# A change to a kernel

A Trainium2 kernel in raw Bass. Each change is traced through the code before it is run; then its result is given, and at the end why.

## The inputs

From the reference program:

~~~python
D_MODEL = 1024
BATCH = 1
SEQ = 256
DEPTH = 2
DEC_BATCH = 8
DEC_SEQ = 16
PAST_LEN = 512
CHUNK = 64
QBLK = 128
N_MIXERS = 2
N_MLA = (DEPTH + 1) // 2
N_RET = DEPTH // 2
MLA_HEADS = D_MODEL // 128
QK_NOPE = 128
QK_ROPE = 64
V_HEAD = 128
Q_LORA = 3 * D_MODEL // 8
KV_LORA = D_MODEL // 4
MLA_SCALE = (QK_NOPE + QK_ROPE) ** -0.5
RET_HEADS = 4
RET_DK = D_MODEL // RET_HEADS
RET_DV = 2 * D_MODEL // RET_HEADS
FFN_DIM = 256 * ((8 * D_MODEL // 3 + 255) // 256)
EPS = 1e-6
ROPE_THETA = 10000.0
kernel_name = 'mla_retention_macaron_stream_step'
_drawn_inputs = setup_inputs
def setup_inputs(seed: int = 0) -> dict:
    key = jax.random.key(seed)
    ks = iter(jax.random.split(key, 40))
    D, F = D_MODEL, FFN_DIM
    def nrm(shape, scale=1.0):
        return jax.random.normal(next(ks), shape, jnp.float32) * scale
    def gain(shape):
        return 1.0 + 0.01 * jax.random.normal(next(ks), shape, jnp.float32)
    return {
        'x_prompt': nrm((BATCH, SEQ, D)),
        'x_sample': nrm((DEC_BATCH, DEC_SEQ, D)),
        'cache_ckv': nrm((N_MLA, DEC_BATCH, PAST_LEN, KV_LORA)),
        'cache_kpe': nrm((N_MLA, DEC_BATCH, PAST_LEN, QK_ROPE)),
        'state_ret': nrm((N_RET, DEC_BATCH, RET_HEADS, RET_DK, RET_DV)),
        'norm_ffn1': gain((DEPTH, D)),
        'w_ffn1_gate': nrm((DEPTH, D, F), D ** -0.5),
        'w_ffn1_up': nrm((DEPTH, D, F), D ** -0.5),
        'w_ffn1_down': nrm((DEPTH, F, D), F ** -0.5),
        'norm_mix': gain((DEPTH, D)),
        'w_dq': nrm((N_MLA, D, Q_LORA), D ** -0.5),
        'q_norm': gain((N_MLA, Q_LORA)),
        'w_uq': nrm((N_MLA, Q_LORA, MLA_HEADS * (QK_NOPE + QK_ROPE)), Q_LORA ** -0.5),
        'w_dkv': nrm((N_MLA, D, KV_LORA + QK_ROPE), D ** -0.5),
        'kv_norm': gain((N_MLA, KV_LORA)),
        'w_uk': nrm((N_MLA, KV_LORA, MLA_HEADS, QK_NOPE), KV_LORA ** -0.5),
        'w_uv': nrm((N_MLA, KV_LORA, MLA_HEADS, V_HEAD), KV_LORA ** -0.5),
        'w_o_mla': nrm((N_MLA, MLA_HEADS * V_HEAD, D), (MLA_HEADS * V_HEAD) ** -0.5),
        'w_ret_in': nrm((N_RET, D, 2 * RET_HEADS * RET_DK + 2 * RET_HEADS * RET_DV), D ** -0.5),
        'ret_gn': gain((N_RET, RET_HEADS * RET_DV)),
        'w_ret_out': nrm((N_RET, RET_HEADS * RET_DV, D), (RET_HEADS * RET_DV) ** -0.5),
        'norm_ffn2': gain((DEPTH, D)),
        'w_ffn2_gate': nrm((DEPTH, D, F), D ** -0.5),
        'w_ffn2_up': nrm((DEPTH, D, F), D ** -0.5),
        'w_ffn2_down': nrm((DEPTH, F, D), F ** -0.5),
        'norm_final': gain((D,)),
    }
def setup_inputs(seed=0):
    import zlib
    import numpy as np
    out = dict(_drawn_inputs(seed))
    spreads = {}
    factors = {'norm_ffn1': 6.905,
     'norm_mix': 3.635,
     'q_norm': 8.0,
     'kv_norm': 5.83,
     'ret_gn': 64.0,
     'norm_ffn2': 21.911,
     'norm_final': 31.365}
    for name, (base, spread) in spreads.items():
        noise = np.random.default_rng([zlib.crc32(name.encode()), seed]).standard_normal(out[name].shape)
        drawn = base * np.exp(spread * noise) if base else spread * noise
        out[name] = jnp.asarray(drawn.astype(out[name].dtype))
    for name, factor in factors.items():
        out[name] = (out[name] * factor).astype(out[name].dtype)
    return out
~~~

## The kernel

This version passes the check below. Parts that the changes do not touch are left out, as marked.

~~~python
import math
from contextlib import ExitStack
import concourse.bass as bass
import numpy as np
from concourse import mybir
from concourse.alu_op_type import AluOpType as ALU
F32 = mybir.dt.float32
F32R = mybir.dt.float32r
ACT = mybir.ActivationFunctionType
AX = mybir.AxisListType
P = 128
D_MODEL, SEQ, DEPTH, DEC_BATCH, DEC_SEQ, PAST_LEN = 1024, 256, 2, 8, 16, 512
CHUNK, QBLK = 64, 128
MLA_HEADS, NOPE, ROPE, Q_LORA, KV_LORA = D_MODEL // 128, 128, 64, 3 * D_MODEL // 8, D_MODEL // 4
MLA_SCALE = (NOPE + ROPE) ** -0.5
RET_HEADS = 4
RET_DK, RET_DV = D_MODEL // RET_HEADS, 2 * D_MODEL // RET_HEADS
FFN_DIM = 256 * ((8 * D_MODEL // 3 + 255) // 256)
EPS = 1e-6
ROPE_THETA = 10000.0
T = SEQ + DEC_BATCH * DEC_SEQ
TT = T // P
KD = D_MODEL // P
KF = FFN_DIM // P
KQ = Q_LORA // P
KV = KV_LORA // P
# ... lines 27 to 33 left out
KV_GAIN = Q_GAIN + KQ
RET_GAIN = KV_GAIN + KV
NG = RET_GAIN + RET_HEADS * RET_DV // P
N_NORMS = 3 * DEPTH + 1
STORES = 3 * TT
def stream_kernel(nc, a, out):
    ctx = ExitStack()
    with ctx:
        def sb(name, shape, dt=F32, where=ctx):
            return where.enter_context(nc.sbuf_tensor(name, shape, dt))
# ... lines 44 to 49 left out
        def sem(name):
            if name not in sems:
                sems[name] = ctx.enter_context(nc.semaphore(name))
            return sems[name]
        X = sb("X", [P, KD, T])
        XH = sb("XH", [P, KD, T], F32R)
        XL = sb("XL", [P, KD, T], F32R)
        RAW = sb("RAW", [P, 2, SLOT])
        WH = sb("WH", [P, 2, SLOT], F32R)
        WL = sb("WL", [P, 2, SLOT], F32R)
        gains = sb("gains", [P, NG])
        ident = sb("ident", [P, P])
        ones = sb("ones", [P, P])
        rsb = sb("rsb", [P, T + TT])
# ... lines 64 to 67 left out
        bank = [ctx.enter_context(nc.psum_tensor(f"bank{i}", [P, 512], F32)) for i in range(8)]
        gate_ps, up_ps, down_ps, norm_ps, misc_ps = bank[0:2], bank[2:4], bank[4:6], bank[6], bank[7]
# ... lines 70 to 72 left out
            gs = sb("gs", [P, 2, T], F32, r)
# ... lines 74 to 82 left out
        hi_done, lo_done, multiplied = sem("hi_done"), sem("lo_done"), sem("multiplied")
# ... lines 84 to 108 left out
        def product(pe, ps, w, k, xh, xl, first, last):
            wh, wl = w(WH, k), w(WL, k)
            pe.matmul(ps, wh, xh, start=first, stop=False)
            pe.matmul(ps, wh, xl, start=False, stop=False)
            return pe.matmul(ps, wl, xh, start=False, stop=last)
# ... lines 114 to 196 left out
                self.gate_done, self.scaled = sem("gate_done"), sem("gate_scaled")
# ... lines 198 to 200 left out
            def slot(self, c):
                return c % 2
# ... lines 203 to 356 left out
                sp.dma_start(dst, ytok[:, t, :]).then_inc(sem("stored"), 16)
# ... lines 358 to 404 left out
        class Mla:
# ... lines 406 to 409 left out
            def look_act(self, act, q):
                c = self.c0 + q + 2
                if self.widths[q + 2]:
                    split_hi(act, c, c % 2, c // 2, self.widths[q + 2])
            def look_dve(self, dve, q):
                if self.widths[q + 2]:
                    split_lo(dve, self.c0 + q + 2, (self.c0 + q) % 2, self.widths[q + 2])
# ... lines 417 to 450 left out
                                sp.dma_start(dst, tok[:, t, lo:hi]).then_inc(sem("stored"), 16)
# ... lines 452 to 584 left out
                def turn(h):
                    pe.wait_ge(sem("m_pr"), 2 * (h + 1))
                    if h < 2:
                        pe.wait_ge(sem("m_tok"), TT)
                    if h >= 2:
                        pe.wait_ge(sem("m_prT"), h - 1)
                    for i in range(SC // P):
                        mm = pe.transpose(down_ps[h % 2][:, i * P:(i + 1) * P], pr[:, h % 2, i * P:(i + 1) * P], ident[:, :])
                    mm.then_inc(sem("m_prTurned"), 1)
# ... lines 594 to 655 left out
                def turn(b):
                    pe.wait_ge(sem("m_ps"), b + 1)
                    if b == 0:
                        pe.wait_ge(sem("m_ol"), MLA_HEADS)
                    if b >= 1:
                        pe.wait_ge(sem("m_psT"), 2 * b)
                    for k in range(NC + 1):
                        ps = down_ps[1][:, k * P:(k + 1) * P] if k < NC else norm_ps[:, 0:P]
                        mm = pe.transpose(ps, ps_[:, b % 2, k * P:(k + 1) * P], ident[:, :])
                    mm.then_inc(sem("m_psTurned"), 1)
# ... lines 666 to 692 left out
            def act(self, act):
# ... lines 694 to 714 left out
                for i in range(MLA_HEADS + 3):
# ... lines 716 to 725 left out
                    if 0 <= h < MLA_HEADS:
# ... lines 727 to 730 left out
                        for blk in range(NP):
                            n = (blk + 1) * QBLK
                            act.activation(pr[:, h % 2, at:at + n], up_ps[h % 2][:, at:at + n], ACT.Exp,
                                           bias=stat[:, h % 2, 2 + blk:3 + blk], scale=MLA_SCALE,
                                           accum_out=stat[:, h % 2, 4 + blk:5 + blk]).then_inc(sem("m_exp"), 1)
# ... lines 736 to 748 left out
                for i in range(DEC_BATCH + 3):
# ... lines 750 to 757 left out
                    if 0 <= b < DEC_BATCH:
                        act.wait_ge(sem("m_snegmax"), b + 1)
                        act.wait_ge(sem("m_zero"), b + 1)
                        act.activation(ps_[:, b % 2, PAST], up_ps[1][:, :], ACT.Exp, bias=stat[:, b % 2, 2:3], scale=MLA_SCALE,
                                       accum_out=stat[:, b % 2, 4:5]).then_inc(sem("m_sexp"), 1)
                        at = PAST_LEN + b * DEC_SEQ
                        act.activation(ps_[:, b % 2, at:at + DEC_SEQ], down_ps[0][:, 0:DEC_SEQ], ACT.Exp,
                                       bias=stat[:, b % 2, 2:3], scale=MLA_SCALE,
                                       accum_out=stat[:, b % 2, 5:6]).then_inc(sem("m_sexp"), 1)
# ... lines 767 to 779 left out
                act.wait_ge(sem("stored"), 16 * 2 * TT)
# ... lines 781 to 784 left out
            def dve(self, dve):
                c0 = self.c0
# ... lines 787 to 819 left out
                for g in range(4):
                    q = 3 + g
                    for part in range(3):
                        dve.wait_ge(*((multiplied, c0 + q + 1) if part == 2 else (sem("m_part0"), 3 + 2 * g + part + 1)))
                        dst = qn[:, 2 * g + part, :] if part < 2 else pe_raw[:, :]
# ... lines 825 to 834 left out
                for i in range(MLA_HEADS + 3):
# ... lines 836 to 841 left out
                    if 0 <= h < MLA_HEADS:
                        dve.wait_ge(sem("m_scores"), h + 1)
                        at = 0
# ... lines 845 to 855 left out
                        at = 0
# ... lines 857 to 861 left out
                for i in range(DEC_BATCH + 3):
                    b = i
                    if b < DEC_BATCH:
# ... lines 865 to 867 left out
                        dve.tensor_copy(kt[0:ROPE, b % 2, KV, :], up_ps[0][0:ROPE, :]).then_inc(sem("m_kt_dve"), 1)
# ... lines 869 to 875 left out
                    if 0 <= b < DEC_BATCH:
                        st = stat[:, b % 2, :]
                        dve.wait_ge(sem("m_sscores"), b + 1)
                        dve.tensor_reduce(st[:, 0:1], up_ps[1][:, :], AX.X, ALU.max).then_inc(sem("m_smax"), 1)
                        dve.tensor_reduce(st[:, 1:2], down_ps[0][:, 0:DEC_SEQ], AX.X, ALU.max).then_inc(sem("m_smax"), 1)
                        dve.wait_ge(sem("m_smax"), 3 * b + 2)
                        dve.tensor_tensor(st[:, 3:4], st[:, 0:1], st[:, 1:2], ALU.max).then_inc(sem("m_smax"), 1)
                        dve.wait_ge(sem("m_smax"), 3 * b + 3)
                        dve.tensor_scalar(st[:, 2:3], st[:, 3:4], -MLA_SCALE, None, ALU.mult).then_inc(sem("m_snegmax"), 1)
                        dve.wait_ge(sem("m_sexp"), 2 * (b + 1))
                        dve.tensor_tensor(st[:, 6:7], st[:, 4:5], st[:, 5:6], ALU.add).then_inc(sem("m_sinv"), 1)
                        dve.wait_ge(sem("m_sinv"), 2 * b + 1)
                        dve.reciprocal(st[:, 7:8], st[:, 6:7]).then_inc(sem("m_sinv"), 1)
                        dve.wait_ge(sem("m_sinv"), 2 * b + 2)
                        dve.tensor_scalar(ps_[:, b % 2, :], ps_[:, b % 2, :], st[:, 7:8], None, ALU.mult).then_inc(sem("m_ps"), 1)
                for i in range(2):
                    dve.wait_ge(sem("m_oh"), MLA_HEADS + i + 1)
                    dve.tensor_tensor(XL[:, 4 * i:4 * i + 4, SEQ:T], down_ps[i][:, :].rearrange("p (h n) -> p h n", h=4),
                                      XH[:, 4 * i:4 * i + 4, SEQ:T].bitcast(F32), ALU.subtract).then_inc(sem("m_ol"), 1)
                for g in range(KD // 2):
                    for part in range(2):
                        m = 2 * g + part
                        dve.wait_ge(*((multiplied, c0 + 7 + g + 1) if part else (sem("m_o_part0"), g + 1)))
# ... lines 899 to 901 left out
                dve.wait_ge(sem("stored"), 16 * 2 * TT)
# ... lines 903 to 905 left out
            def pool(self, pool):
                pool.wait_ge(multiplied, self.c0)
# ... lines 908 to 911 left out
                for name, src, n, total, ready in (("q", cq, KQ, acc_q, 0), ("kv", ckv, KV, acc_kv, KQ)):
                    for t in range(n):
# ... lines 914 to 916 left out
                        dst = sq[:, 0, :] if t else total[:, :]
                        pool.tensor_tensor(dst, src[:, t, :], src[:, t, :], ALU.mult)\
                            .then_inc(sem(f"m_sq_{name}" if t else f"m_acc_{name}"), 1)
                        if t:
                            pool.wait_ge(sem(f"m_sq_{name}"), t)
                            pool.tensor_tensor(total[:, :], total[:, :], sq[:, 0, :], ALU.add).then_inc(sem(f"m_acc_{name}"), 1)
                pool.wait_ge(sem("m_rope"), 3 + 3 * 4)
                pool.tensor_copy(qps[:, :, :, :], qp[:, :, SEQ:T].rearrange("p h (b q) -> p b h q", b=DEC_BATCH))\
                    .then_inc(sem("m_qps"), 1)
                for b in range(DEC_BATCH):
                    if b == 0:
                        pool.wait_ge(sem("m_prT"), MLA_HEADS)
                        pool.wait_ge(sem("m_ol"), MLA_HEADS)
                    if b >= 2:
                        pool.wait_ge(sem("m_psTurned"), b - 1)
# ... lines 932 to 938 stand in the diff
        with ExitStack() as r:
            rtab = sb("rtab", [P, 2, T], F32, r)
            rturn = sb("rturn", [P, 2, T], F32, r)
            hc = sb("hc", [P, HC], F32, r)
            rot4 = sb("rot4", [P, 4, T], F32, r)
            qT = sb("qT", [P, D, T], F32, r)
            kT = sb("kT", [P, D, T], F32, r)
            kz = sb("kz", [P, 4, RET_DK], F32, r)
            vt = sb("vt", [P, TT, HV], F32, r)
# ... lines 948 to 956 stand in the diff
            zf = sb("zf", [P, 2, T], F32, r)
            zh = sb("zh", [P, E, T], F32R, r)
# ... lines 959 to 969 stand in the diff
            def look_dve(self, dve, h, q):
                split_lo(dve, self.c0 + q + 2 + self.PER * h, (self.c0 + q) % 2, SLOT)
            def sp(self, sp):
                win = a["w_ret_in"][0].rearrange("(k p) n -> p k n", p=P)
                wout = a["w_ret_out"][0].rearrange("(k p) n -> p k n", p=P)
                first, second = (0, KD * P), (KD * P, 2 * KD * P)
                k0, v0 = RET_HEADS * RET_DK, 2 * RET_HEADS * RET_DK
                g0 = v0 + RET_HEADS * HV
                def chunk(h, q, pieces):
# ... lines 979 to 997 stand in the diff
                    for j in range(2):
                        chunk(h, 4 + j, tiles(h * HV + (g0 + j * 2 * P)))
# ... lines 1000 to 1021 stand in the diff
            def pe(self, pe):
                pe.wait_ge(sem("xl"), KD * (self.s + 1))
                norm_sum_pe(pe, self.s)
                with pe.Fori(0, RET_HEADS) as h:
                    self.pe_head(pe, h)
            def pe_head(self, pe, h):
                c = self.c0 + self.PER * h
                def slot(q):
                    return (self.c0 + q) % 2
                def columns(q, banks, free=None):
                    pe.wait_ge(lo_done, c + (q + 1))
                    if free:
                        pe.wait_ge(*free)
                    for part, ps in enumerate(banks):
                        for k in range(KD):
                            mm = product(pe, ps[:, 0:T], lambda W, k: W[:, slot(q), (part * KD + k) * P:(part * KD + k + 1) * P],
                                         k, XH[:, k, :], XL[:, k, :], k == 0, k == KD - 1)
                        mm.then_inc(multiplied if part else sem("r_part"), 1)
                def values(q, banks, free=None):
                    pe.wait_ge(lo_done, c + (q + 1))
                    if free:
                        pe.wait_ge(*free)
                    for t, ps in enumerate(banks):
                        for k in range(KD):
                            wh, wl = WH[:, slot(q), k * 2 * P:(k + 1) * 2 * P], WL[:, slot(q), k * 2 * P:(k + 1) * 2 * P]
                            xh, xl = XH[:, k, t * P:(t + 1) * P], XL[:, k, t * P:(t + 1) * P]
                            pe.matmul(ps[:, 0:2 * P], xh, wh, start=(k == 0), stop=False)
# ... lines 1049 to 1125 stand in the diff
                for m in range(KD):
                    norm_tile_act(act, self.s + 1, m, gain(KD * (self.s + 1) + m), self.x_base)
                norm_root_act(act, self.s + 1)
            def act_head(self, act, h):
# ... lines 1130 to 1170 stand in the diff
                    dve.wait_ge(self.stored[i], 16)
                    ins = dve.tensor_tensor(rturn[:, i, :], rtab[:, i, :], rsb[:, 0:T], ALU.mult)
                    ins.then_inc(sem("r_rturn"), 1)
                dve.wait_ge(sem("r_rturn"), 2)
                dve.tensor_copy(rst[:, 2, 3:4], ones[:, 0:1]).then_inc(self.x_done, 1)
                with dve.Fori(0, RET_HEADS) as h:
                    self.dve_head(dve, h)
                for m in range(KD):
                    norm_tile_dve(dve, self.s + 1, m, gain(KD * (self.s + 1) + m))
                norm_root_dve(dve, self.s + 1)
            def dve_head(self, dve, h):
                c = self.c0 + self.PER * h
                cos, sin = rturn[:, 0, :], rturn[:, 1, :]
                for i in range(2):
# ... lines 1185 to 1260 stand in the diff
                        pool.tensor_tensor(dst[:, 1, :], rot4[:, 1, :], rot4[:, 3, :], ALU.add).then_inc(sem("r_T"), 1)
                        if i == 0:
# ... lines 1263 to 1272 stand in the diff
        c_last = c_ret + Retention.PER * RET_HEADS
        whole, half = (SLOT, SLOT), (0, 0)
        phases = [Ffn(0, 0, 1, 0, 0, whole), Mla(1, c_mla, whole), Ffn(1, 0, 2, 2, c_mla + Mla.N_CHUNKS, whole),
                  Ffn(2, 1, 1, 3, c_mla + Mla.N_CHUNKS + C, whole), Retention(4, c_ret), Ffn(3, 1, 2, 5, c_last, half)]
        block = ctx.enter_context(nc.Block())
        @block.sync
# ... lines 1279 to 1286 stand in the diff
                if isinstance(ph, Retention):
                    ph.sp_end(sp)
            sp.wait_ge(sem("stored"), 16 * STORES)
        @block.gpsimd
        def _(pool):
            start_pool(pool)
            norm_sums_pool(pool, 0)
            for ph in phases:
# ... lines 1295 to 1313 left out
def constants():
# ... lines 1315 to 1320 left out
    turn, half = np.zeros((P, P), f), ROPE // 2
# ... lines 1322 to 1325 left out
    cos, sin = angles(ROPE)
    mla = np.concatenate([turn, np.tile(cos, (4, 1)), np.tile(sin, (4, 1))], axis=1)
    lg = np.log(f(1.0) - f(2.0) ** (-5.0 - np.arange(RET_HEADS, dtype=f))).astype(f).astype(np.float64)
    scale = RET_DK ** -0.5
# ... lines 1330 to 1364 left out
~~~

## The check

Each version is built for the chip and then run in the instruction-level simulator with its race detector on. The run must end, and the outputs must be finite and agree with the reference within bounds. A version can fail by a data race, a semaphore race, a deadlock, NaN or inf, wrong values, a read of memory that it has not written, or a refusal by the build. The simulator fills memory that was never written with NaN and refuses most reads of bytes that still belong to an earlier tile.

## Change 1, to the kernel above

~~~diff
--- before.py
+++ after.py
@@ -932,7 +932,9 @@
                     pool.memset(ps_[:, b % 2, NEW], 0.0).then_inc(sem("m_zero"), 1)
                 norm_sums_pool(pool, self.s + 1)
         HV, E, D = RET_DV, RET_DV // P, RET_DK // P
-        ST_SLOTS = 4
+        PAIR = 2 * DEC_SEQ
+        PAIRS = DEC_BATCH // 2
+        N_NEW = D * (DEC_BATCH + 1)
         HC = 4 * P + P + 8
         DECAY, XI, ZETA = slice(0, 4 * P), slice(4 * P, 5 * P), 5 * P
         G16 = ZETA + 4
@@ -948,9 +950,9 @@
             gt = sb("gt", [P, 2, T], F32, r)
             sg = sb("sg", [P, E, T], F32, r)
             at_ = sb("at_", [P, 4 * P], F32, r)
-            qz = sb("qz", [P, D, DEC_BATCH * (P + DEC_SEQ)], F32, r)
-            st = sb("st", [P, ST_SLOTS, D, HV], F32, r)
-            ns = sb("ns", [P, 2, D, HV], F32, r)
+            qz = sb("qz", [P, D, DEC_BATCH * PAIR], F32, r)
+            st = sb("st", [P, DEC_BATCH, D, HV], F32, r)
+            mark = sb("mark", [P, 5], F32, r)
             nsp = sb("nsp", [P, D, HV], F32, r)
             on = sb("on", [P, TT, HV], F32, r)
             rst = sb("rst", [P, 3, 4], F32, r)
@@ -959,11 +961,20 @@
             zl = sb("zl", [P, E, T], F32R, r)
         class Retention:
             PER = 8
-            STORES = (16 * (DEC_BATCH // 2 + 1), 16 * (DEC_BATCH // 2))
+            STORES = (16 * PAIRS, 16 * (PAIRS + 1))
             def __init__(self, s, c0):
                 self.s, self.c0 = s, c0
                 self.stored = (sem("r_stored0"), sem("r_stored1"))
+                self.st_in = (sem("r_st_in0"), sem("r_st_in1"))
                 self.x_base = 1 + KD * (RET_HEADS - 1)
+            Q_BANKS, K_BANKS = (bank[1], bank[7]), (bank[2], bank[3])
+            V_BANKS = ((bank[0], bank[4], bank[5]), (bank[6], bank[1], bank[7]))
+            TURNED_K, SCORES = (bank[2], bank[2], bank[3]), bank[4]
+            O_BANKS = (bank[5], bank[6], bank[7])
+            G_BANKS = (bank[0], bank[1], bank[0], bank[1])
+            NEW_BANKS = (bank[2:6] * 3) + [bank[2], bank[3], bank[4], bank[6], bank[7], bank[1]]
+            TURNED_O = (bank[6], bank[7], bank[0], bank[5])
+            OUT_BANKS = (bank[0], bank[5], bank[2], bank[3], bank[4], bank[6], bank[0], bank[5])
             def look_act(self, act, h, q):
                 c, s = self.c0 + q + 2, (self.c0 + q) % 2
                 split_hi(act, c + self.PER * h, s, c // 2 + self.PER // 2 * h, SLOT)
@@ -979,19 +990,9 @@
                     load(sp, self.c0 + q + self.PER * h, (self.c0 + q) % 2, pieces)
                 def tiles(col):
                     return [(first, win[:, :, bass.ds(col, P)]), (second, win[:, :, bass.ds(col + P, P)])]
-                def head_of(x, h):
-                    return x.rearrange("h (d p) e -> p (h d) e", p=P)[:, bass.ds(h * D, D), :]
-                def state(src, b):
-                    sp.dma_start(st[:, b % ST_SLOTS, :, :], src).then_inc(sem(f"r_st_in{b % ST_SLOTS}"), 16)
                 with sp.Fori(0, RET_HEADS) as h:
                     chunk(h, 0, tiles(h * RET_DK))
                     chunk(h, 1, tiles(h * RET_DK + k0))
-                    tables = a["c_ret"][:, bass.ds(h * HC, HC)]
-                    old = [head_of(a["state_ret"][0, b], h) for b in range(DEC_BATCH)]
-                    sp.wait_ge(self.x_done, KD * h + 1)
-                    sp.dma_start(hc[:, :], tables).then_inc(sem("r_hc_in"), 16)
-                    for b in range(ST_SLOTS):
-                        state(old[b], b)
                     for j in range(2):
                         w = win[:, :, bass.ds(h * HV + (v0 + j * 2 * P), 2 * P)]
                         chunk(h, 2 + j, [(first, w[:, 0:KD // 2, :]), (second, w[:, KD // 2:KD, :])])
@@ -1000,22 +1001,9 @@
                     for j in range(2):
                         w = wout[:, :, j * 4 * P:(j + 1) * 4 * P]
                         chunk(h, 6 + j, [(first, w[:, bass.ds(h * E, E // 2), :]), (second, w[:, bass.ds(h * E + E // 2, E // 2), :])])
-                    dst = head_of(out["new_state_prompt"][0, 0], h)
-                    new = [head_of(out["new_state_sample"][0, b], h) for b in range(DEC_BATCH)]
-                    sp.wait_ge(sem("r_ns"), 18 * h + 2)
-                    sp.dma_start(dst, nsp[:, :, :]).then_inc(self.stored[0], 16)
-                    for b in range(DEC_BATCH):
-                        sp.wait_ge(sem("r_ns"), 18 * h + (2 + 2 * (b + 1)))
-                        sp.dma_start(new[b], ns[:, b % 2, :, :]).then_inc(self.stored[b % 2], 16)
-                        if b + ST_SLOTS < DEC_BATCH:
-                            state(old[b + ST_SLOTS], b + ST_SLOTS)
             @property
             def x_done(self):
                 return sem(f"x_ready{self.s + 1}")
-            def sp_start(self, sp):
-                sp.wait_ge(multiplied, self.c0)
-                for i in range(2):
-                    sp.dma_start(rtab[:, i, :], a["c_rtab"][:, i * T:(i + 1) * T]).then_inc(self.stored[i], 16)
             def sp_end(self, sp):
                 for i in range(2):
                     sp.wait_ge(self.stored[i], self.STORES[i] * RET_HEADS + 16)
@@ -1049,77 +1037,104 @@
                             pe.matmul(ps[:, 0:2 * P], xh, wl, start=False, stop=False)
                             mm = pe.matmul(ps[:, 0:2 * P], xl, wh, start=False, stop=(k == KD - 1))
                         mm.then_inc(multiplied if t == TT - 1 else sem("r_part"), 1)
+                columns(0, self.Q_BANKS)
                 pe.wait_ge(self.x_done, KD * h + 1)
-                columns(0, (gate_ps[0], up_ps[0]))
-                columns(1, (gate_ps[1], up_ps[1]))
-                values(2, (down_ps[0], down_ps[1], norm_ps))
-                values(3, (gate_ps[0], up_ps[0], misc_ps), (sem("r_rot"), 8 * h + 4))
-                columns(4, (gate_ps[1], up_ps[1]), (sem("r_rot"), 8 * h + 8))
-                columns(5, (down_ps[0], down_ps[1]), (sem("r_v"), 6 * h + 3))
+                columns(1, self.K_BANKS)
+                values(2, self.V_BANKS[0])
+                values(3, self.V_BANKS[1], (sem("r_rot"), 8 * h + 4))
                 pe.wait_ge(sem("r_T"), 4 * h + 4)
-                pe.wait_ge(sem("r_v"), 6 * h + 6)
-                for t in range(TT):
-                    ps = (norm_ps, norm_ps, misc_ps)[t]
+                for t, ps in enumerate(self.TURNED_K):
                     for d in range(D):
                         at = (t % 2 * D + d) * P
                         mm = pe.transpose(ps[:, at:at + P], kT[:, d, t * P:(t + 1) * P], ident[:, :])
                 mm.then_inc(sem("r_k_turned"), 1)
+                pe.wait_ge(sem("r_v"), 6 * h + 2)
                 for at, ks, qs in ((0, slice(0, P), slice(0, SEQ)), (2 * P, slice(P, SEQ), slice(P, SEQ)),
                                    (3 * P, slice(SEQ, T), slice(SEQ, T))):
                     n = qs.stop - qs.start
                     for d in range(D):
-                        mm = pe.matmul(gate_ps[0][:, at:at + n], kT[:, d, ks], qT[:, d, qs], start=(d == 0), stop=(d == D - 1))
+                        mm = pe.matmul(self.SCORES[:, at:at + n], kT[:, d, ks], qT[:, d, qs], start=(d == 0), stop=(d == D - 1))
                 mm.then_inc(sem("r_scores"), 1)
+                o0, o1, os = self.O_BANKS
+                pe.wait_ge(sem("r_v"), 6 * h + 6)
+                pe.wait_ge(sem("r_qz"), D * h + D)
+                for odd in range(2):
+                    pe.wait_ge(self.st_in[odd], 16 * PAIRS * h + 16 * PAIRS)
+                    for d in range(D):
+                        for j in range(PAIRS):
+                            b = 2 * j + odd
+                            pe.matmul(os[j * PAIR:(j + 1) * PAIR, :], qz[:, d, b * PAIR:(b + 1) * PAIR], st[:, b, d, :],
+                                      start=(odd == 0 and d == 0), stop=False)
                 pe.wait_ge(sem("r_at"), h + 1)
-                pe.matmul(up_ps[0][:, :], at_[:, 0:P], vt[:, 0, :], start=True, stop=True)
-                pe.wait_ge(sem("r_gt"), 4 * h + 4)
-                pe.matmul(gate_ps[1][:, :], at_[:, P:2 * P], vt[:, 0, :], start=True, stop=False)
-                pe.matmul(gate_ps[1][:, :], at_[:, 2 * P:3 * P], vt[:, 1, :], start=False, stop=True).then_inc(sem("r_o"), 1)
-                ring = (norm_ps, misc_ps, down_ps[0])
-                pe.wait_ge(sem("r_kz"), 4 * h + 4)
+                pe.matmul(os[:, :], at_[:, 3 * P:4 * P], vt[:, 2, :], start=False, stop=True)
+                pe.matmul(o0[:, :], at_[:, 0:P], vt[:, 0, :], start=True, stop=True)
+                pe.matmul(o1[:, :], at_[:, P:2 * P], vt[:, 0, :], start=True, stop=False)
+                pe.matmul(o1[:, :], at_[:, 2 * P:3 * P], vt[:, 1, :], start=False, stop=True).then_inc(sem("r_o"), 1)
+                def new_states(part):
+                    odd, d = part // D, part % D
+                    if part == 0:
+                        pe.wait_ge(sem("r_kz"), 4 * h + 4)
+                        pe.wait_ge(sem("r_on"), TT * h + 1)
+                    for j in range(PAIRS):
+                        n = PAIRS * part + j
+                        if part:
+                            pe.wait_ge(sem("r_ns"), N_NEW * h + (n - PAIRS + 1))
+                        if part == 3 and j == 3:
+                            pe.wait_ge(sem("r_z"), E * h + 1)
+                        rows = slice(j * PAIR, (j + 1) * PAIR)
+                        pe.matmul(self.NEW_BANKS[n][:, :], kz[rows, 2 + odd, d * P:(d + 1) * P], vt[rows, 2, :],
+                                  start=True, stop=True).then_inc(sem("r_new"), 1)
+                def gate(n):
+                    q, part = 4 + n // 2, n % 2
+                    if part == 0:
+                        pe.wait_ge(lo_done, c + (q + 1))
+                    if n >= 2:
+                        pe.wait_ge(sem("r_gt"), E * h + (n - 1))
+                    for k in range(KD):
+                        mm = product(pe, self.G_BANKS[n][:, 0:T], lambda W, k: W[:, slot(q), (part * KD + k) * P:(part * KD + k + 1) * P],
+                                     k, XH[:, k, :], XL[:, k, :], k == 0, k == KD - 1)
+                    mm.then_inc(multiplied if part else sem("r_part"), 1)
+                def turn(e):
+                    for t in range(TT):
+                        mm = pe.transpose(self.TURNED_O[e][:, t * P:(t + 1) * P], on[:, t, e * P:(e + 1) * P], ident[:, :])
+                    mm.then_inc(sem("r_o_turned"), 1)
+                for n in range(3):
+                    gate(n)
+                    new_states(n)
+                pe.wait_ge(sem("r_on"), TT * h + TT)
+                turn(0)
+                turn(1)
+                gate(3)
+                pe.wait_ge(sem("r_gt"), E * h + 3)
+                turn(2)
+                pe.wait_ge(sem("r_ns"), N_NEW * h + 3 * PAIRS)
+                turn(3)
+                new_states(3)
                 for d in range(D):
+                    if d == 0:
+                        pe.wait_ge(sem("r_z"), E * h + 2)
+                    else:
+                        pe.wait_ge(sem("r_gt"), E * h + E)
                     for t in range(2):
-                        mm = pe.matmul(ring[d][:, :], kz[:, t, d * P:(d + 1) * P], vt[:, t, :], start=(t == 0), stop=(t == 1))
+                        mm = pe.matmul(self.NEW_BANKS[4 * PAIRS + d][:, :], kz[:, t, d * P:(d + 1) * P], vt[:, t, :],
+                                       start=(t == 0), stop=(t == 1))
                     mm.then_inc(sem("r_new"), 1)
-                so = down_ps[1]
-                pe.matmul(so[:, :], at_[:, 3 * P:4 * P], vt[:, 2, :], start=True, stop=False)
-                pe.wait_ge(sem("r_qz"), 2 * h + 2)
-                for b in range(DEC_BATCH):
-                    pe.wait_ge(sem(f"r_st_in{b % ST_SLOTS}"), 16 * (DEC_BATCH // ST_SLOTS) * h + 16 * (b // ST_SLOTS + 1))
-                    for d in range(D):
-                        mm = pe.matmul(so[:, :], qz[:, d, b * P:(b + 1) * P], st[:, b % ST_SLOTS, d, :], start=False,
-                                       stop=(b == DEC_BATCH - 1 and d == D - 1))
-                    if b == DEC_BATCH - 1:
-                        mm.then_inc(sem("r_o"), 1)
-                    rows = slice(b // 2 * 2 * DEC_SEQ, (b // 2 + 1) * 2 * DEC_SEQ)
-                    for d in range(D):
-                        j = 2 + 2 * b + d
-                        if j >= 3:
-                            pe.wait_ge(sem("r_ns"), 18 * h + (j - 2))
-                        pe.matmul(ring[j % 3][:, :], kz[rows, 2 + b % 2, d * P:(d + 1) * P], vt[rows, 2, :],
-                                  start=True, stop=True).then_inc(sem("r_new"), 1)
-                    if b == DEC_BATCH // 2:
-                        self.pe_turn(pe, h, (0, 1))
-                self.pe_turn(pe, h, (2,))
-                for q in (6, 7):
-                    pe.wait_ge(lo_done, c + (q + 1))
-                    banks = (norm_ps, misc_ps, down_ps[0], down_ps[1]) if q == 6 else (gate_ps[0], up_ps[0], gate_ps[1], up_ps[1])
-                    if q == 6:
-                        pe.wait_ge(sem("r_ns"), 18 * h + 18)
-                    for m, ps in enumerate(banks):
-                        for k in range(E):
-                            if q == 6 and m == 0:
-                                pe.wait_ge(sem("r_zl"), E * h + (k + 1))
-                            mm = product(pe, ps[:, 0:T], lambda W, k: W[:, slot(q), (4 * k + m) * P:(4 * k + m + 1) * P],
-                                         k, zh[:, k, :], zl[:, k, :], k == 0, k == E - 1)
-                        mm.then_inc(multiplied if m == 3 else sem("r_out"), 1)
-            def pe_turn(self, pe, h, ts):
-                pe.wait_ge(sem("r_on"), 3 * h + (ts[-1] + 1))
-                for e, ps in enumerate((gate_ps[0], up_ps[0], gate_ps[1], up_ps[1])):
-                    for t in ts:
-                        mm = pe.transpose(ps[:, t * P:(t + 1) * P], on[:, t, e * P:(e + 1) * P], ident[:, :])
-                    if ts[-1] == TT - 1:
-                        mm.then_inc(sem("r_o_turned"), 1)
+                for m, ps in enumerate(self.OUT_BANKS):
+                    q = 6 + m // 4
+                    if m % 4 == 0:
+                        pe.wait_ge(lo_done, c + (q + 1))
+                    if m == 0:
+                        pe.wait_ge(sem("r_z"), E * h + 3)
+                    if m == 2:
+                        pe.wait_ge(sem("r_ns"), N_NEW * h + N_NEW)
+                    if m >= 6:
+                        pe.wait_ge(self.x_done, KD * h + (m - 6 + 2))
+                    for k in range(E):
+                        if m == 0:
+                            pe.wait_ge(sem("r_zl"), E * h + (k + 1))
+                        mm = product(pe, ps[:, 0:T], lambda W, k: W[:, slot(q), (4 * k + m % 4) * P:(4 * k + m % 4 + 1) * P],
+                                     k, zh[:, k, :], zl[:, k, :], k == 0, k == E - 1)
+                    mm.then_inc(multiplied if m % 4 == 3 else sem("r_out"), 1)
             def act(self, act):
                 with act.Fori(0, RET_HEADS) as h:
                     self.act_head(act, h)
@@ -1130,41 +1145,48 @@
                 c = self.c0 + self.PER * h
                 self.look_act(act, h, 0)
                 self.look_act(act, h, 1)
-                for j in range(2):
-                    for t, ps in enumerate((down_ps[0], down_ps[1], norm_ps) if j == 0 else (gate_ps[0], up_ps[0], misc_ps)):
+                def value_tiles(j):
+                    for t, ps in enumerate(self.V_BANKS[j]):
                         if t < TT - 1:
                             act.wait_ge(sem("r_part"), 8 * h + (2 + 2 * j + t + 1))
                         else:
                             act.wait_ge(multiplied, c + (2 + j + 1))
                         act.activation(vt[:, t, j * 2 * P:(j + 1) * 2 * P], ps[:, 0:2 * P], ACT.Copy,
                                        scale=rsb[:, T + t:T + t + 1]).then_inc(sem("r_v"), 1)
-                    self.look_act(act, h, 2 + j)
-                for e in range(E):
+                def silu(e):
                     act.wait_ge(sem("r_gt"), E * h + (e + 1))
                     act.activation(sg[:, e, :], gt[:, e % 2, :], ACT.Silu).then_inc(sem("r_sg"), 1)
-                    if e % 2:
-                        self.look_act(act, h, 4 + e // 2)
+                def z_hi(e):
+                    act.wait_ge(sem("r_z"), E * h + (e + 1))
+                    act.activation(zh[:, e, :], zf[:, e % 2, :], ACT.Copy).then_inc(sem("r_zh"), 1)
+                value_tiles(0)
+                self.look_act(act, h, 2)
+                value_tiles(1)
                 act.wait_ge(sem("r_hc_in"), 16 * h + 16)
                 act.wait_ge(sem("r_k_turned"), h + 1)
-                for i, src in enumerate((norm_ps[:, 0:RET_DK], norm_ps[:, RET_DK:2 * RET_DK], misc_ps[:, 0:RET_DK], misc_ps[:, 0:RET_DK])):
+                t0, t1, ts = (ps[:, at:at + RET_DK] for ps, at in zip(self.TURNED_K, (0, RET_DK, 0)))
+                for i, src in enumerate((t0, t1, ts, ts)):
                     act.activation(kz[:, i, :], src, ACT.Copy, scale=hc[:, ZETA + i:ZETA + i + 1]).then_inc(sem("r_kz"), 1)
-                def normalise(ts, o, v):
-                    banks = (up_ps[0], gate_ps[1], down_ps[1])
-                    act.wait_ge(sem("r_o"), 2 * h + o)
-                    for t in ts:
-                        act.activation(on[:, t, :], banks[t][:, :], ACT.Square, accum_out=rst[:, 0, t:t + 1]).then_inc(sem("r_sq"), 1)
-                    act.wait_ge(sem("r_var"), 4 * h + v)
-                    act.activation(rst[:, 2, ts[0]:ts[-1] + 1], rst[:, 1, ts[0]:ts[-1] + 1], ACT.Sqrt).then_inc(sem("r_root"), 1)
-                    act.wait_ge(sem("r_root"), 2 * h + o)
-                    for t in ts:
-                        act.activation(on[:, t, :], banks[t][:, :], ACT.Copy, scale=rst[:, 2, t:t + 1]).then_inc(sem("r_on"), 1)
-                normalise((0, 1), 1, 2)
-                normalise((2,), 2, 4)
-                for e in range(E):
-                    act.wait_ge(sem("r_z"), E * h + (e + 1))
-                    act.activation(zh[:, e, :], zf[:, e % 2, :], ACT.Copy).then_inc(sem("r_zh"), 1)
-                self.look_act(act, h, 6)
-                self.look_act(act, h, 7)
+                self.look_act(act, h, 3)
+                act.wait_ge(sem("r_o"), h + 1)
+                for t in range(TT):
+                    act.activation(on[:, t, :], self.O_BANKS[t][:, :], ACT.Square, accum_out=rst[:, 0, t:t + 1]).then_inc(sem("r_sq"), 1)
+                act.wait_ge(sem("r_var"), 2 * h + 2)
+                act.activation(rst[:, 2, 0:TT], rst[:, 1, 0:TT], ACT.Sqrt).then_inc(sem("r_root"), 1)
+                act.wait_ge(sem("r_root"), h + 1)
+                for t in range(TT):
+                    act.activation(on[:, t, :], self.O_BANKS[t][:, :], ACT.Copy, scale=rst[:, 2, t:t + 1]).then_inc(sem("r_on"), 1)
+                silu(0)
+                silu(1)
+                self.look_act(act, h, 4)
+                silu(2)
+                z_hi(0)
+                z_hi(1)
+                silu(3)
+                z_hi(2)
+                z_hi(3)
+                for q in (5, 6, 7):
+                    self.look_act(act, h, q)
             def dve(self, dve):
                 dve.wait_ge(sem("rs"), self.s + 1)
                 for i in range(2):
@@ -1185,76 +1207,95 @@
                     dve.wait_ge(sem("r_part"), 8 * h + (i + 1))
                     if i:
                         dve.wait_ge(sem("r_T"), 4 * h + 2)
-                    dve.tensor_tensor(rot4[:, 0, :], gate_ps[i][:, 0:T], cos, ALU.mult).then_inc(sem("r_rot"), 1)
-                    dve.tensor_tensor(rot4[:, 1, :], gate_ps[i][:, 0:T], sin, ALU.mult).then_inc(sem("r_rot"), 1)
+                    x1, x2 = (self.Q_BANKS, self.K_BANKS)[i]
+                    dve.tensor_tensor(rot4[:, 0, :], x1[:, 0:T], cos, ALU.mult).then_inc(sem("r_rot"), 1)
+                    dve.tensor_tensor(rot4[:, 1, :], x1[:, 0:T], sin, ALU.mult).then_inc(sem("r_rot"), 1)
                     dve.wait_ge(multiplied, c + (i + 1))
-                    dve.tensor_tensor(rot4[:, 2, :], up_ps[i][:, 0:T], sin, ALU.mult).then_inc(sem("r_rot"), 1)
-                    dve.tensor_tensor(rot4[:, 3, :], up_ps[i][:, 0:T], cos, ALU.mult).then_inc(sem("r_rot"), 1)
+                    dve.tensor_tensor(rot4[:, 2, :], x2[:, 0:T], sin, ALU.mult).then_inc(sem("r_rot"), 1)
+                    dve.tensor_tensor(rot4[:, 3, :], x2[:, 0:T], cos, ALU.mult).then_inc(sem("r_rot"), 1)
                     self.look_dve(dve, h, i)
                 self.look_dve(dve, h, 2)
+                dve.wait_ge(sem("r_hc_in"), 16 * h + 16)
+                dve.wait_ge(sem("r_scores"), h + 1)
+                dve.tensor_tensor(at_[:, :], self.SCORES[:, :], hc[:, DECAY], ALU.mult).then_inc(sem("r_at"), 1)
                 self.look_dve(dve, h, 3)
-                for e in range(E):
+                dve.wait_ge(sem("r_sq"), TT * h + TT)
+                dve.tensor_scalar(rst[:, 1, 0:TT], rst[:, 0, 0:TT], 1.0 / HV, EPS, ALU.mult, ALU.add).then_inc(sem("r_var"), 1)
+                dve.wait_ge(sem("r_var"), 2 * h + 1)
+                dve.reciprocal(rst[:, 1, 0:TT], rst[:, 1, 0:TT]).then_inc(sem("r_var"), 1)
+                def gate(e):
                     if e % 2:
                         dve.wait_ge(multiplied, c + (4 + e // 2 + 1))
                     else:
                         dve.wait_ge(sem("r_part"), 8 * h + (6 + e // 2 + 1))
                     if e >= 2:
                         dve.wait_ge(sem("r_sg"), E * h + (e - 1))
-                    ps = (gate_ps[1], up_ps[1], down_ps[0], down_ps[1])[e]
-                    dve.tensor_tensor(gt[:, e % 2, :], ps[:, 0:T], rsb[:, 0:T], ALU.mult).then_inc(sem("r_gt"), 1)
-                    if e % 2:
-                        self.look_dve(dve, h, 4 + e // 2)
-                dve.wait_ge(sem("r_hc_in"), 16 * h + 16)
-                dve.wait_ge(sem("r_scores"), h + 1)
-                dve.tensor_tensor(at_[:, :], gate_ps[0][:, :], hc[:, DECAY], ALU.mult).then_inc(sem("r_at"), 1)
-                def variance(t0, t1, v):
-                    dve.wait_ge(sem("r_sq"), 3 * h + t1)
-                    dve.tensor_scalar(rst[:, 1, t0:t1], rst[:, 0, t0:t1], 1.0 / HV, EPS, ALU.mult, ALU.add).then_inc(sem("r_var"), 1)
-                    dve.wait_ge(sem("r_var"), 4 * h + v)
-                    dve.reciprocal(rst[:, 1, t0:t1], rst[:, 1, t0:t1]).then_inc(sem("r_var"), 1)
-                variance(0, 2, 1)
-                ring = (norm_ps, misc_ps, down_ps[0])
-                for j in range(18):
-                    dve.wait_ge(sem("r_new"), 18 * h + (j + 1))
-                    if j < 2:
-                        if j == 0:
-                            dve.wait_ge(self.stored[0], self.STORES[0] * h + 16)
-                        dve.tensor_copy(nsp[:, j, :], ring[j][:, :]).then_inc(sem("r_ns"), 1)
-                        continue
-                    b, d = j // 2 - 1, j % 2
-                    if b >= 1 and d == 0:
-                        dve.wait_ge(self.stored[b % 2], self.STORES[b % 2] * h + 16 * (b // 2 + (2, 1)[b % 2]))
-                    dve.scalar_tensor_tensor(ns[:, b % 2, d, :], st[:, b % ST_SLOTS, d, :], hc[:, G16:G16 + 1], ring[j % 3][:, :],
-                                             ALU.mult, ALU.add).then_inc(sem("r_ns"), 1)
-                variance(2, 3, 3)
-                for e in range(E):
+                    dve.tensor_tensor(gt[:, e % 2, :], self.G_BANKS[e][:, 0:T], rsb[:, 0:T], ALU.mult).then_inc(sem("r_gt"), 1)
+                def new_states(part):
+                    odd, d = part // D, part % D
+                    for j in range(PAIRS):
+                        n = PAIRS * part + j
+                        dve.wait_ge(sem("r_new"), N_NEW * h + (n + 1))
+                        old = st[:, 2 * j + odd, d, :]
+                        dve.scalar_tensor_tensor(old, old, hc[:, G16:G16 + 1], self.NEW_BANKS[n][:, :],
+                                                 ALU.mult, ALU.add).then_inc(sem("r_ns"), 1)
+                def z(e):
                     dve.wait_ge(sem("r_o_turned"), E * h + (e + 1))
+                    dve.wait_ge(sem("r_sg"), E * h + (e + 1))
                     if e >= 2:
                         dve.wait_ge(sem("r_zl"), E * h + (e - 1))
-                    ps = (gate_ps[0], up_ps[0], gate_ps[1], up_ps[1])[e]
-                    dve.scalar_tensor_tensor(zf[:, e % 2, :], ps[:, 0:T], gains[:, bass.ds(E * h + (RET_GAIN + e), 1)], sg[:, e, :],
-                                             ALU.mult, ALU.mult).then_inc(sem("r_z"), 1)
-                    if e >= 1:
-                        self.dve_zl(dve, h, e - 1)
-                self.dve_zl(dve, h, E - 1)
-                for q in (6, 7):
-                    banks = (norm_ps, misc_ps, down_ps[0], down_ps[1]) if q == 6 else (gate_ps[0], up_ps[0], gate_ps[1], up_ps[1])
-                    for m, ps in enumerate(banks):
-                        if m < 3:
-                            dve.wait_ge(sem("r_out"), 6 * h + (3 * (q - 6) + m + 1))
-                        else:
-                            dve.wait_ge(multiplied, c + (q + 1))
-                        mm = 4 * (q - 6) + m
-                        dve.tensor_tensor(X[:, mm, :], X[:, mm, :], ps[:, 0:T], ALU.add).then_inc(self.x_done, 1)
-                    self.look_dve(dve, h, q)
+                    dve.scalar_tensor_tensor(zf[:, e % 2, :], self.TURNED_O[e][:, 0:T], gains[:, bass.ds(E * h + (RET_GAIN + e), 1)],
+                                             sg[:, e, :], ALU.mult, ALU.mult).then_inc(sem("r_z"), 1)
+                for e in range(2):
+                    gate(e)
+                    new_states(e)
+                self.look_dve(dve, h, 4)
+                gate(2)
+                new_states(2)
+                z(0)
+                z(1)
+                self.dve_zl(dve, h, 0)
+                self.dve_zl(dve, h, 1)
+                gate(3)
+                z(2)
+                z(3)
+                self.dve_zl(dve, h, 2)
+                self.dve_zl(dve, h, 3)
+                new_states(3)
+                dve.wait_ge(self.stored[1], self.STORES[1] * h + 16)
+                for d in range(D):
+                    n = 4 * PAIRS + d
+                    dve.wait_ge(sem("r_new"), N_NEW * h + (n + 1))
+                    dve.tensor_copy(nsp[:, d, :], self.NEW_BANKS[n][:, :]).then_inc(sem("r_ns"), 1)
+                self.look_dve(dve, h, 5)
+                for m, ps in enumerate(self.OUT_BANKS):
+                    if m % 4 < 3:
+                        dve.wait_ge(sem("r_out"), 6 * h + (3 * (m // 4) + m % 4 + 1))
+                    else:
+                        dve.wait_ge(multiplied, c + (6 + m // 4 + 1))
+                    dve.tensor_tensor(X[:, m, :], X[:, m, :], ps[:, 0:T], ALU.add).then_inc(self.x_done, 1)
+                    if m % 4 == 3:
+                        self.look_dve(dve, h, 6 + m // 4)
             def dve_zl(self, dve, h, e):
                 dve.wait_ge(sem("r_zh"), E * h + (e + 1))
                 dve.tensor_tensor(zl[:, e, :], zf[:, e % 2, :], zh[:, e, :].bitcast(F32), ALU.subtract).then_inc(sem("r_zl"), 1)
             def pool(self, pool):
                 pool.wait_ge(multiplied, self.c0)
+                for i in range(2):
+                    pool.dma_start(rtab[:, i, :], a["c_rtab"][:, i * T:(i + 1) * T]).then_inc(self.stored[i], 16)
                 pool.memset(qz[:, :, :], 0.0).then_inc(sem("r_zero"), 1)
                 pool.wait_ge(sem("r_zero"), 1)
+                def head_of(x, h):
+                    return x.rearrange("h (d p) e -> p (h d) e", p=P)[:, bass.ds(h * D, D), :]
+                def wait_at_mark(i, count, value):
+                    pool.wait_ge(count, value)
+                    pool.tensor_tensor(mark[:, i:i + 1], ones[:, 0:1], ones[:, 0:1], ALU.mult).then_inc(sem("r_mark"), 1)
                 with pool.Fori(0, RET_HEADS) as h:
+                    pool.dma_start(hc[:, :], a["c_ret"][:, bass.ds(h * HC, HC)]).then_inc(sem("r_hc_in"), 16)
+                    for odd in range(2):
+                        wait_at_mark(odd, self.stored[odd], self.STORES[odd] * h + 16)
+                        for b in range(odd, DEC_BATCH, 2):
+                            pool.dma_start(st[:, b, :, :], head_of(a["state_ret"][0, b], h)).then_inc(self.st_in[odd], 16)
                     for i, dst in enumerate((qT, kT)):
                         pool.wait_ge(sem("r_rot"), 8 * h + (4 * i + 4))
                         pool.tensor_tensor(dst[:, 0, :], rot4[:, 0, :], rot4[:, 2, :], ALU.subtract).then_inc(sem("r_T"), 1)
@@ -1263,10 +1304,17 @@
                             pool.wait_ge(sem("r_hc_in"), 16 * h + 16)
                             pool.wait_ge(sem("r_T"), 4 * h + 2)
                             for d in range(D):
-                                pool.tensor_tensor(qz[:, d, :].rearrange("p (b n) -> p b n", n=P + DEC_SEQ)[:, :, 0:DEC_SEQ],
-                                                   qT[:, d, SEQ:T].rearrange("p (b n) -> p b n", n=DEC_SEQ),
-                                                   hc[:, XI].rearrange("p (b n) -> p b n", n=DEC_SEQ), ALU.mult)\
-                                    .then_inc(sem("r_qz"), 1)
+                                def runs(x, n):
+                                    return x.rearrange("p (j e n) -> p j e n", e=n, n=DEC_SEQ)
+                                pool.tensor_tensor(runs(qz[:, d, :], 4)[:, :, 0:4:3, :], runs(qT[:, d, SEQ:T], 2),
+                                                   runs(hc[:, XI], 2), ALU.mult).then_inc(sem("r_qz"), 1)
+                    for odd in range(2):
+                        wait_at_mark(2 + odd, sem("r_ns"), N_NEW * h + 2 * PAIRS * (odd + 1))
+                        for b in range(odd, DEC_BATCH, 2):
+                            pool.dma_start(head_of(out["new_state_sample"][0, b], h), st[:, b, :, :])\
+                                .then_inc(self.stored[odd], 16)
+                    wait_at_mark(4, sem("r_ns"), N_NEW * h + N_NEW)
+                    pool.dma_start(head_of(out["new_state_prompt"][0, 0], h), nsp[:, :, :]).then_inc(self.stored[1], 16)
                 norm_sums_pool(pool, self.s + 1, self.x_base)
         C = 2 * KD + KF
         c_mla, c_ret = C, 3 * C + Mla.N_CHUNKS
@@ -1279,8 +1327,6 @@
         def _(sp):
             start_sp(sp)
             for ph in phases:
-                if isinstance(ph, Retention):
-                    ph.sp_start(sp)
                 ph.sp(sp)
             end_sp(sp)
             for ph in phases:
~~~

### Trace

1. The hunks, in order.
 - Constants: `ST_SLOTS` goes; `PAIR`=32, `PAIRS`=4, `N_NEW`=18 arrive.
 - Buffers: `qz` becomes [P,2,256], `st` holds 8 states, `ns` goes, `mark` [P,5] is new.
 - Class: `STORES`=(64,80), `st_in` is a pair, and bank tables are named.
 - SP: the state and `hc` traffic and `sp_start` go.
 - PE: `columns(0)` precedes the `x_done` wait; sample attention uses 32-row outputs; new states, gates and turns interleave.
 - ACT and DVE: reordered to match, with an in-place update of `st`.
 - Pool: gains the `rtab`, `hc` and `st` DMAs and all stores, behind `wait_at_mark`.

2. Space. Old `qz`+`st`+`ns` = 9216+16384+8192 = 33792 B. New `qz`+`st`+`mark` = 2048+32768+20 = 34836 B. Growth is about 1 KiB; the total cannot be formed.

3. `qz` layout. `runs(qz,4)[:, :, 0:4:3, :]` picks, in each 64-column group j, runs 0 and 3: sample 2j in columns 64j..64j+15 and sample 2j+1 in 64j+48..64j+63. PE takes `qz[:, d, b*32:(b+1)*32]`, so b=2j fills rows 0-15 of its pair and b=2j+1 rows 16-31. The rest is zero from the memset, waited through `r_zero`. All three operands have free shape 4x2x16.

4. Do the partial outputs accumulate? `os[j*32:(j+1)*32]` starts at 0, 32, 64 and 96. `start` is set once per j, at odd=0, d=0. The Trainium skill's PSUM page gives the zero region as bank x written quadrants, so the four starts are independent. Later matmuls add, and the 128-row `at_` matmul with `start=False` adds over set bits everywhere. These start partitions are legal column tiles.

5. Is `columns(0)` before `x_done` safe on banks 1 and 7? For h>=1 their last contents are new-state entries 17 and 16. PE waited `r_ns` 18h+18 at m==2 of the preceding head, so both were read. For h=0, bank 1 was an FFN gate bank, consumed before the `xl` wait. Bank 7 is `misc_ps`; the norm helper is left out. `rsb`'s T+TT columns would fit one bank (387 of 512), so nothing printed shows a norm use of bank 7.

6. Other banks in a head.
 - K in 2,3 follows the `x_done` wait.
 - Values in 0,4,5 follow it too; values in 6,1,7 wait `r_rot` 8h+4, the Q reads.
 - Turned K (2,2,3) waits `r_T` 4h+4.
 - Scores (4) wait `r_v` 6h+2; outputs (5,6,7) wait `r_v` 6h+6.
 - New-state part 0 waits `r_kz` for 2,3, `r_at` came before for 4, and `r_on` 3h+1 frees 5.
 - n=4 waits `r_ns` >= 18h+1; n=11 waits 18h+8; n=15 moves to bank 6 after `r_z` 4h+1.
 - Turns 6,7 follow `r_on` 3h+3; turn(2) on bank 0 follows `r_gt` 4h+3; turn(3) on bank 5 follows `r_ns` 18h+12.
 - n=16 (bank 7) waits `r_z` 4h+2, n=17 (bank 1) waits `r_gt` 4h+4.
 - Output m=0 waits `r_z` 4h+3; m=1 on bank 5 follows `r_zl` 4h+4, after `z(3)`; m=2 waits `r_ns` 18h+18; m=6,7 wait the adds of m=0,1.
 Each reuse has its read behind a wait.

7. Counts. `r_part` is 2+4+2=8 per head: gate(0) gives 8h+7, gate(2) gives 8h+8, as DVE awaits. `multiplied` runs c+1..c+8. `r_o` once, `r_var` twice, `r_sq` three times, `r_ns` 18 times: all match their waits. `r_out` is 6 per head.

8. Is there a cycle? ACT runs silu 0,1, look 4, silu 2, z_hi 0,1, silu 3, z_hi 2,3. DVE runs gate 0,1, look 4, gate 2, z 0,1, zl 0,1, gate 3, z 2,3. Look 4 needs chunk 4 consumed, which gate(1) on PE gives. z_hi(0) needs z(0), which needs turn(0), which PE issues before gate(3). silu(3) needs DVE gate(3), behind zl(1), behind z_hi(1). PE new_states(3) precedes the output products, and DVE serves it after zl(3). PE m=4 needs chunk 7: ACT's look 5 follows z_hi(3), DVE's precedes the adds. Every dependency points backwards.

9. DMA semaphores. `st_in[odd]` receives 4x16=64 per head and PE waits 64h+64, so it awaits the full sum. `stored[0]` is 16 + 64 per head; `stored[1]` is 16 + 80 per head. Reload waits 64h+16 and 80h+16, hence every previous store. DVE's `nsp` wait of 80h+16 was already forced by that reload before any head-h store, so a current increment cannot stand in. `sp_end` sums the same.

10. `st` in place. PE reads old states in the `os` matmuls before any `r_new`; DVE writes after `r_new`, with one PSUM operand. Stores wait `r_ns` 18h+8 for even samples (parts 0,1) and 18h+16 for odd (parts 2,3).

11. `hc` lost its `x_done` wait. For h>=1 Pool reaches that DMA after `r_ns` 18(h-1)+18. That count follows DVE's own reads, PE's waits on `r_kz`, `r_qz` and `r_at`, and so all `hc` readers. For h=0 it follows `pool.wait_ge(multiplied, self.c0)`, as the `qz` memset does. `rtab` is behind the same wait, replacing `sp_start`.

12. `mark`: five separate columns, read by nobody, rewritten once per head by the same Pool queue. Between a column's write and its rewrite in the next head, Pool waits for `r_T` 4h+2, which a later Pool instruction raises. `ones` is an existing SBUF constant.

13. At the end, the last head's `st` and `nsp` stores may still read SBUF when `Ffn(3)` begins, and `st` now spans bytes from which nothing was stored before. The FFN allocations and any guard there are left out. The earlier version likewise left its last `ns` and `nsp` stores to `sp_end`. This stays open and is not a finding.

14. Forecast: no printed line yields a fault. The riskiest new access is the in-place `st` update with its reload, closed by `wait_at_mark(odd, self.stored[odd], ...)`. What doubt remains is the unseen reuse in step 13 and bank 7 in step 5. The version is expected to pass.

Verdict before the run: it passes the check (chance of passing: 70 in 100).

### Result

The version failed with a data race.

~~~text
RaceCondition: Single-core race (core 0)
WRITE(gs) without proper synchronization with prior op READ(st) that updates r_stored1 to 304, but this WRITE only waited on r_stored1 >= 256. The prior op is SDMA packets on SWDGE queue 0 (qPoolDynamic) engines 0,1,2,3,4,5,6,7,8,9,10,11,12,13,14,15 (#71 on engine 0).
Prior Instruction I-810 :  PL DMACopy out=[dt.float32@new_state_sample_dram_set:R[Pool_tmp_762][[512, 128], [65536, 2], [1, 512]], R64[Pool_bcreg1_lo:Pool_bcreg1_hi]] in=[dt.float32@st_set+5120:[[8192, 128], [512, 2], [1, 512]], R64[Pool_bcreg1_lo:Pool_bcreg1_hi]] queue=qPoolDynamic mode=Copy oob_is_err=True cce_op=AluOpType.bypass single_packet=False ant_dge_precooked=False  update:S[r_stored1]+=16
Current Instruction I-3165 : DVE TensorTensor wait:S[gate_done]>=R[DVE_tmp_3162] out=[dt.float32@gs_set:[[768, 128], [1, 384]]] in=[dt.float32@bank0_set:[[512, 128], [1, 384]], dt.float32@rsb_set:[[387, 128], [1, 384]]] op=AluOpType.mult  update:S[gate_scaled]++1
~~~

## Trying a fix

Step 13 left this open: I-810 stores `st[:, 5]` in the last head, raising `r_stored1` to 304 of 336, while DVE, having waited only for `nsp`'s 80*3+16 = 256, writes `gs`. As in `Mla`, DVE and ACT must await full totals of both semaphores before leaving.

~~~diff
--- before.py
+++ after.py
@@ -1142,4 +1142,6 @@
                     norm_tile_act(act, self.s + 1, m, gain(KD * (self.s + 1) + m), self.x_base)
                 norm_root_act(act, self.s + 1)
+                for i in range(2):
+                    act.wait_ge(self.stored[i], self.STORES[i] * RET_HEADS + 16)
             def act_head(self, act, h):
                 c = self.c0 + self.PER * h
@@ -1201,4 +1203,6 @@
                     norm_tile_dve(dve, self.s + 1, m, gain(KD * (self.s + 1) + m))
                 norm_root_dve(dve, self.s + 1)
+                for i in range(2):
+                    dve.wait_ge(self.stored[i], self.STORES[i] * RET_HEADS + 16)
             def dve_head(self, dve, h):
                 c = self.c0 + self.PER * h
~~~

The totals are 64*4+16 = 272 and 80*4+16 = 336, so both waits count every store of `st` and `nsp`. Pool issues those stores before its `norm_sums_pool`, and they need only `r_ns` from the finished heads, so no cycle arises. No buffer changes. The remaining risk is a reuse in the left-out `Ffn` lines by another engine, ordered by neither wait, or a later fault that this race hid. Chance of passing: 83 in 100.

The patched version passed the check.

The pass confirms that the reported DVE race is gone; the patched version was not run on a chip. The DVE wait for both full totals cures the fault. The message names only a DVE write and `r_stored1`, so the wait for `r_stored0` and the ACT hunk, not run alone, are not shown to be needed, and "must await" goes further than the run shows. What DVE and ACT issue after these waits no longer overlaps the last stores.

## Why change 1 failed

The rule comes from the Trainium skill's DMA page: only the full completion increment shows that a whole DMA has finished, so its source bytes may be reused behind that count, or behind another wait that is ordered after the DMA's reads. Before the change, DVE's own waits covered every store but those of `ns` for b = 6 and 7, which SP's queue likely covered. A chip has no ordering here either: a late store could write FFN data to the output.

The trace in hindsight. Step 13 reached the place and dropped it: "This stays open and is not a finding." It leaned on "The earlier version likewise left its last `ns` and `nsp` stores to `sp_end`", which does not show the new stores safe. That sentence is also wrong about `nsp`: at b = 6 the earlier DVE awaited `self.stored[0]` at 80h + 80, which includes that head's `nsp` store. Step 13 also says that the FFN allocations are left out, yet the line `gs = sb("gs", [P, 2, T], F32, r)` is printed, and `gs` is the buffer that the message names.

The two `ns` stores that were left sat on SP's queue, where later weight loads likely followed them, with PE awaiting the chunks through `lo_done`. Within one ring a later packet's write comes after an earlier packet's read, so such loads order the old reads of `ns` on every ring that both use. Most of the `Ffn` lines are left out, so this stays likely. On Pool's queue no printed DMA follows the stores, and that cover is lost.

Printed code gave the test. Step 9 had the totals, 16 + 64 and 16 + 80 per head, but never set the final sums against the last value that DVE awaits. `Mla` closes both engines with a wait on `stored` at `16 * 2 * TT`; `Retention.act` and `Retention.dve` had no printed counterpart until the patched version.

To carry over. When a change moves output stores to another queue or another source buffer in a scope whose bytes a later phase reuses, compare the final count of each store semaphore with the last value awaited by every engine that writes in that later phase. A wait on another engine, or a later DMA on the same rings, covers them only where a semaphore that they await follows it; nothing they await follows `sp_end` on SP.
